# A change to a kernel

A Trainium2 kernel in raw Bass. Each change is traced through the code before it is run; then its result is given, and at the end why.

## The inputs

From the reference program:

~~~python
D_MODEL = 1024
BATCH = 1
SEQ = 1024
DEPTH = 1
DEC_BATCH = 8
DEC_SEQ = 8
PAST_LEN = 1024
PAGE_SIZE = 128
HEAD_DIM = 64
HEADS_PER_GROUP = 4
WINDOWS = (128, 512, 2048)
DILATIONS = (1, 4, 16)
N_GROUPS = len(WINDOWS)
N_ATTN_HEADS = N_GROUPS * HEADS_PER_GROUP
ATTN_WIDTH = N_ATTN_HEADS * HEAD_DIM
ATTN_OUT = HEADS_PER_GROUP * HEAD_DIM
ATTN_SCALE = HEAD_DIM ** -0.5
ROPE_THETA = 10000.0
CONV_WIDTH = 768
CONV_K = 3
IN_SPLITS = (ATTN_WIDTH, 2 * ATTN_WIDTH, 3 * ATTN_WIDTH,
             3 * ATTN_WIDTH + CONV_WIDTH, 3 * ATTN_WIDTH + 2 * CONV_WIDTH,
             3 * ATTN_WIDTH + 3 * CONV_WIDTH, 3 * ATTN_WIDTH + 3 * CONV_WIDTH + D_MODEL)
IN_WIDTH = 3 * ATTN_WIDTH + 3 * CONV_WIDTH + 2 * D_MODEL
N_KEYS = 128
N_EXPERTS = N_KEYS * N_KEYS
PEER_HEADS = 8
PEER_TOPK = 16
PEER_KEY_DIM = 256
PEER_BLOCK = 128
NORM_EPS = 1e-6
kernel_name = 'hybrid_dilated_swa_shortconv_peer_step'
_drawn_inputs = setup_inputs
def setup_inputs(seed: int = 0) -> dict:
    key = jax.random.key(seed)
    ks = iter(jax.random.split(key, 32))
    def nrm(shape, scale):
        return jax.random.normal(next(ks), shape, jnp.float32) * scale
    cache_len = [min(w, PAST_LEN) for w in WINDOWS]
    return {
        'x_prompt': nrm((BATCH, SEQ, D_MODEL), 1.0),
        'x_sample': nrm((DEC_BATCH, DEC_SEQ, D_MODEL), 1.0),
        'cache_kv0': nrm((DEPTH, DEC_BATCH, cache_len[0], 2, HEADS_PER_GROUP, HEAD_DIM), 1.0),
        'cache_kv1': nrm((DEPTH, DEC_BATCH, cache_len[1], 2, HEADS_PER_GROUP, HEAD_DIM), 1.0),
        'cache_kv2': nrm((DEPTH, DEC_BATCH, cache_len[2], 2, HEADS_PER_GROUP, HEAD_DIM), 1.0),
        'state_conv': nrm((DEPTH, DEC_BATCH, CONV_K - 1, CONV_WIDTH), 1.0),
        'c_prompt': nrm((BATCH, D_MODEL), 1.0),
        'c_sample': nrm((DEC_BATCH, D_MODEL), 1.0),
        'norm1_g': 1.0 + nrm((DEPTH, D_MODEL), 0.1),
        'norm2_g': 1.0 + nrm((DEPTH, D_MODEL), 0.1),
        'norm_f_g': 1.0 + nrm((D_MODEL,), 0.1),
        'w_ada': nrm((DEPTH, D_MODEL, 6 * D_MODEL), 0.5 * D_MODEL ** -0.5),
        'b_ada': nrm((DEPTH, 6 * D_MODEL), 0.02),
        'w_in': nrm((DEPTH, D_MODEL, IN_WIDTH), D_MODEL ** -0.5),
        'conv_w': nrm((DEPTH, CONV_K, CONV_WIDTH), CONV_K ** -0.5),
        'w_attn_o': nrm((DEPTH, ATTN_OUT, D_MODEL), ATTN_OUT ** -0.5),
        'w_conv_o': nrm((DEPTH, CONV_WIDTH, D_MODEL), CONV_WIDTH ** -0.5),
        'w_o': nrm((DEPTH, D_MODEL, D_MODEL), D_MODEL ** -0.5),
        'w_query': nrm((DEPTH, D_MODEL, PEER_HEADS * PEER_KEY_DIM), D_MODEL ** -0.5),
        'sub_keys': nrm((DEPTH, 2, N_KEYS, PEER_KEY_DIM // 2), (PEER_KEY_DIM // 2) ** -0.5),
        'expert_u': nrm((DEPTH, N_EXPERTS, D_MODEL), D_MODEL ** -0.5),
        'expert_v': nrm((DEPTH, N_EXPERTS, D_MODEL), PEER_HEADS ** -0.5),
    }
def setup_inputs(seed=0):
    import zlib
    import numpy as np
    out = dict(_drawn_inputs(seed))
    spreads = {}
    factors = {'cache_kv0': 4.717, 'cache_kv1': 4.689, 'cache_kv2': 6.475, 'norm2_g': 2.784}
    for name, (base, spread) in spreads.items():
        noise = np.random.default_rng([zlib.crc32(name.encode()), seed]).standard_normal(out[name].shape)
        drawn = base * np.exp(spread * noise) if base else spread * noise
        out[name] = __import__('jax').numpy.asarray(drawn.astype(out[name].dtype))
    for name, factor in factors.items():
        out[name] = (out[name] * factor).astype(out[name].dtype)
    return out
~~~

## The kernel

This version passes the check below. Parts that the changes do not touch are left out, as marked.

~~~python
from contextlib import ExitStack
import concourse.bass as bass
import numpy as np
from concourse import mybir
F32 = mybir.dt.float32
BF16 = mybir.dt.bfloat16
U32 = mybir.dt.uint32
ALU = mybir.AluOpType
ACT = mybir.ActivationFunctionType
AX = mybir.AxisListType.X
P = 128
D = 1024
# ... lines 13 to 15 left out
NEW = 8
# ... lines 17 to 19 left out
NT = PT + 1
PAST = 1024
HD = 64
# ... lines 23 to 36 left out
HEADS = 8
KEYS = 128
TOPK = 16
KD = 256
GELU = 2 * (2 / np.pi) ** 0.5
LOW = -3e38
# ... lines 43 to 50 left out
def constants():
    half = HD // 2
# ... lines 53 to 59 left out
    key = np.arange(P)[None, None, :]
# ... lines 61 to 101 left out
class Names:
# ... lines 103 to 110 left out
    def sb(self, name, shape, dt=F32):
        return self.ctx.enter_context(self.nc.sbuf_tensor(f"{self.name}_{name}", shape, dt))
    def ps(self, name, shape, dt=F32):
        return self.ctx.enter_context(self.nc.psum_tensor(f"{self.name}_{name}", shape, dt))
    def sem(self, name):
        self.spent.append(self.nc.alloc_semaphore(f"{self.name}_{name}"))
        return self.spent[-1]
    def sems(self, name, n):
        return [self.sem(f"{name}{i}") for i in range(n)]
# ... lines 120 to 124 left out
NQ = 1 + NSEQ
# ... lines 126 to 132 left out
def ada(nc, io, keep):
    with ExitStack() as ctx:
        n = Names(nc, ctx, "ada")
        W, NG = ADA_W, ADA_FIRST
        c, e, sc = n.sb("c", [NQ, D]), n.sb("e", [NQ, D]), n.sb("silu", [NQ, D])
# ... lines 138 to 140 left out
        w_in, ahead = n.sems("w_loaded", 2), n.sem("loaded_ahead")
# ... lines 142 to 145 left out
        def _(sp):
# ... lines 147 to 149 left out
            for g in range(NG):
# ... lines 151 to 153 left out
                if g == 0:
                    sp.dma_start(mod[:], io["b_ada"].broadcast_to([NQ, 6 * D])).then_inc(consts, 16)
                    sp.dma_start(gains[:, 0, :], io["norm1_g"].broadcast_to([NQ, D])).then_inc(consts, 16)
                    sp.dma_start(gains[:, 1, :], io["norm2_g"].broadcast_to([NQ, D])).then_inc(consts, 16)
# ... lines 158 to 181 left out
        def _(dve):
            dve.wait_ge(exp_done, 1)
            dve.tensor_scalar(e[:], e[:], 1.0, None, ALU.add).then_inc(silu_done, 1)
            dve.wait_ge(silu_done, 1)
            dve.reciprocal(sc[:], e[:]).then_inc(silu_done, 1)
            dve.wait_ge(silu_done, 2)
            dve.tensor_tensor(sc[:], sc[:], c[:], ALU.mult).then_inc(silu_done, 1)
# ... lines 189 to 191 left out
            for g in range(NG):
                dve.wait_ge(mm_done, g + 1)
                dve.tensor_tensor(mod[:, g * W:(g + 1) * W], psM[0:NQ, g % 2, :], mod[:, g * W:(g + 1) * W],
                                  ALU.add).then_inc(added, 1)
            dve.wait_ge(added, NG)
            dve.scalar_tensor_tensor(out=mod[:, D:2 * D], in0=mod[:, D:2 * D], scalar=1.0, in1=gains[:, 0, :],
                                     op0=ALU.add, op1=ALU.mult).then_inc(scaled, 1)
# ... lines 199 to 211 left out
def norm(nc, io, keep):
    with ExitStack() as ctx:
# ... lines 214 to 220 left out
        x_in, rows_in = n.sems("x_loaded", XR), n.sem("rows_loaded")
# ... lines 222 to 230 left out
        wa_in, mm_done, mod_added = n.sems("w_ada_loaded", 2), n.sem("mm"), n.sem("mod_added")
# ... lines 232 to 283 left out
        def _(dve):
            dve.wait_ge(rows_in, 64)
            for t in range(FT):
# ... lines 287 to 290 left out
                dve.scalar_tensor_tensor(out=m[0:R, t % 2, :], in0=x[0:R, t % XR, :], scalar=rs[0:R, t:t + 1],
                                         in1=gain[0:R, i, :], op0=ALU.mult, op1=ALU.mult).then_inc(scaled, 1)
# ... lines 293 to 295 left out
                dve.tensor_tensor(h[0:R, t % 2, :], m[0:R, t % 2, :], shift[0:R, i, :],
                                  ALU.add).then_inc(shifted, 1)
                for q in range(3 * t, min(3 * t + 3, NG2)):
                    at = (G0 + q) * W
                    dve.wait_ge(mm_done, q + 1)
                    dve.tensor_tensor(mod[:, at:at + W], psM[0:NQ, q % 2, :], mod[:, at:at + W],
                                      ALU.add).then_inc(mod_added, 1)
            dve.wait_ge(mod_added, NG2)
            dve.scalar_tensor_tensor(out=mod[:, 4 * D:5 * D], in0=mod[:, 4 * D:5 * D], scalar=1.0,
                                     in1=keep["gains"][:, 1, :], op0=ALU.add, op1=ALU.mult).then_inc(mod_scaled, 1)
# ... lines 306 to 322 left out
def qkv(nc, io, keep):
    with ExitStack() as ctx:
# ... lines 325 to 335 left out
        w_in, rope_in = n.sems("w_loaded", RING), n.sem("rope_loaded")
        z_done, m_done, rot_done = n.sem("z"), n.sem("m"), n.sem("rotated")
        v_kept, turned, kept = n.sem("v_kept"), n.sem("turned"), n.sem("kept")
        stored, v_stored = n.sems("stored", ROT), n.sem("v_stored")
# ... lines 340 to 417 left out
        def _(dve):
            dve.wait_ge(rope_in, 16)
            H = HD // 2
            for i in range(NR):
# ... lines 422 to 432 left out
                dve.tensor_tensor(a, z, cos, ALU.mult).then_inc(m_done, 1)
                dve.tensor_tensor(b[:, :, 0:H], z[:, :, H:HD], nsin, ALU.mult).then_inc(m_done, 1)
                dve.tensor_tensor(b[:, :, H:HD], z[:, :, 0:H], sin, ALU.mult).then_inc(m_done, 1)
# ... lines 436 to 440 left out
                dve.tensor_tensor(rot[0:R, i % ROT, :], m1[0:R, i % 2, :], m2[0:R, i % 2, :],
                                  ALU.add).then_inc(rot_done, 1)
# ... lines 443 to 460 left out
def attend(nc, io, keep):
    with ExitStack() as ctx:
# ... lines 463 to 476 left out
        qT, kT, V, oT, ident = keep["qT"], keep["kT"], keep["V"], keep["oT"], keep["ident"]
# ... lines 478 to 483 left out
        for it in range(NI):
# ... lines 485 to 501 left out
        def _(pe):
            def scores(it):
# ... lines 504 to 567 left out
        def _(dve):
            def top(it):
# ... lines 570 to 572 left out
                dve.tensor_scalar(nm[:, it:it + 1], mx[:, it:it + 1], -SCALE, None, ALU.mult).then_inc(negated, 1)
# ... lines 574 to 609 left out
def sampled(nc, io, keep):
    with ExitStack() as ctx:
# ... lines 612 to 622 left out
        k_in, v_in, mask_in = n.sems("k_loaded", 2), n.sems("v_loaded", QB), n.sem("mask_loaded")
        q_clear, q_set = n.sem("q_clear"), n.sems("q_set", QB)
# ... lines 625 to 679 left out
        def _(pe):
# ... lines 681 to 691 left out
            def scores(b):
# ... lines 693 to 755 left out
        def _(dve):
# ... lines 757 to 768 left out
            def top(r):
# ... lines 770 to 773 left out
                dve.tensor_tensor(S[:], psS[:, 0:SCOLS], mask[:], ALU.add).then_inc(masked, 1)
# ... lines 775 to 777 left out
                dve.tensor_scalar(nm[:, r:r + 1], mx[:, r:r + 1], -SCALE, None, ALU.mult).then_inc(negated, 1)
            def probs(r):
# ... lines 780 to 782 left out
                dve.tensor_scalar(pr[:], pr[:], rden[:, r:r + 1], None, ALU.mult).then_inc(normed, 1)
# ... lines 784 to 807 left out
            top(0)
# ... lines 809 to 813 left out
            top(1)
# ... lines 815 to 830 left out
class Link:
    def __init__(self, eng, sem):
        self.eng, self.sem, self.n = eng, sem, 0
    def __call__(self, ins):
        ins.then_inc(self.sem, 1)
        self.n += 1
    def wait(self):
        self.eng.wait_ge(self.sem, self.n)
TAIL = 2 + 2 * NSEQ
JOBS = NT * HEADS
WINDOW = 48
SEG = 3
SEGS_N = NT // SEG
# ... lines 844 to 849 left out
def width(s):
    return TOPK // 2 if s // HEADS == PS else TOPK
def rows_before(s):
    return TOPK * s - TOPK // 2 * min(max(s - PS * HEADS, 0), HEADS)
def tile_of_row(r):
    return next(t for t in range(NT) if r < rows_before(HEADS * (t + 1)))
def on_vector(s, k):
    return k in ((1, 3, 5, 7, 9, 11, 13, 15) if s < WINDOW else (2, 5, 8, 11, 14))
def added_by():
    on_pe, on_dve = {}, {}
    for s in range(JOBS):
# ... lines 861 to 864 left out
def item_of(j):
    t, h = divmod(j, HEADS)
    g, i = divmod(t, SEG)
    return (g * HEADS + h) * SEG + i
# ... lines 869 to 872 left out
def chain_order():
    order = [("state",)]
    for g in range(SEGS_N):
# ... lines 876 to 899 left out
        if g == SEGS_N - 1:
            order += [("tail", c) for c in range(2)]
        first, n = g * SEG * HEADS, SEG * HEADS
        for i in range(n + 2):
            if i == 2:
                order += [("turn", g, SEG - 1, c) for c in range(2)]
            order += [(name, first + i - lag) for lag, name in enumerate(("project", "turn_q", "score"))
# ... lines 907 to 918 left out
def weight_blocks():
    order = []
    for g in range(SEGS_N):
# ... lines 922 to 927 left out
        order += [("out", g, c) for c in range(len(OUT_COLS))] + [("wq", g, h) for h in range(HEADS)]
    parts, ready, seen = {"conv": 3, "mix": 4, "k": 3, "v": 3}, {}, [0] * WB
    for b, key in enumerate(order):
# ... lines 931 to 933 left out
def last_chain_of(key):
# ... lines 935 to 940 left out
        it = 2 * SEG * (j + 1) - 1
# ... lines 942 to 948 left out
    return "project", (g * HEADS + j) * SEG + SEG - 1
# ... lines 950 to 955 left out
class Pace:
    def __init__(self, program):
        self.program = program
        self.at = next(program, None)
    def up_to(self, n):
        while self.at is not None and self.at <= n:
            self.at = next(self.program, None)
def peer(nc, io, keep):
    with ExitStack() as ctx:
# ... lines 965 to 970 stand in the diff
        w, hT, oT, mT = n.sb("w", [P, WB, DC * M]), keep["hT"], keep["oT"], n.sb("mT", [P, DC, M])
        mask, identb = keep["mask"], keep["identb"]
        arena = n.sb("arena", [P, 7 * D])
        zT = arena[:, 0:CT * M].rearrange("p (j m) -> p j m", j=CT)
        at = CT * M
# ... lines 976 to 989 left out
        at = CT * M
# ... lines 991 to 997 left out
        flat = mT[:].rearrange("p j m -> p (j m)")
        qT_seg = flat[:, 0:6 * M].rearrange("p (j m) -> p j m", j=6)
        o = flat[:, 6 * M:6 * M + 2 * P].rearrange("p (s m) -> p s m", s=2)
# ... lines 1001 to 1003 left out
        rope = n.sb("rope", [P, SEG, 2 * HD])
        mx, nm, den, rden = n.sb("mx", [P, 5]), n.sb("nm", [P, 2]), n.sb("den", [P, 2, 5]), n.sb("rden", [P, 2])
        tailT = oT[0:TAIL].rearrange("p c m -> p (c m)")
# ... lines 1007 to 1020 stand in the diff
        sel = n.sb("sel", [P, 2, TOPK])
        nbest, eg, dg, rg = n.sb("nbest", [P, 1]), n.sb("eg", [P, TOPK]), n.sb("dg", [P, 1]), n.sb("rg", [P, 1])
        gates, idx = n.sb("gates", [P, 2, TOPK]), n.sb("idx", [P, 4, TOPK], U32)
        act_, g1, g2, g3, g4 = (n.sb(a, [P, TOPK]) for a in ("act", "g1", "g2", "g3", "g4"))
        coef = n.sb("coef", [P, 4, TOPK])
# ... lines 1026 to 1028 left out
        filled, emptied = n.sems("bank_filled", NB), n.sems("bank_emptied", NB)
        w_in = n.sems("w_loaded", WB)
        n_rows_in, n_x_in, n_squared, n_rooted, n_shifted = (
            n.sem("norm_rows_loaded"), n.sems("norm_x_loaded", 2), n.sem("norm_squared"), n.sem("norm_rooted"),
            n.sem("norm_shifted"))
        rope_in, rot_done, m_done = n.sem("rope_loaded"), n.sem("rotated"), n.sem("m")
        k_stored, v_stored, cache_stored = n.sems("k_stored", 2), n.sems("v_stored", 2), n.sems("cache_stored", 5)
        top_set, negated, expd, inverted, weighed = (
            n.sem("top_set"), n.sem("negated"), n.sem("exp"), n.sem("inverted"), n.sem("weighed"))
        mixed, rows_in, x_in = n.sem("mixed"), n.sem("rows_loaded"), n.sems("x_loaded", 2)
# ... lines 1039 to 1045 stand in the diff
        gelu_in, gelu_exp, coef_set, diag_set = n.sem("gelu_in"), n.sem("gelu_exp"), n.sem("coef_set"), n.sem("diag_set")
        gate_in, gainf_in, xf_in = n.sem("gate_loaded"), n.sem("gainf_loaded"), n.sem("xf_loaded")
        summed, gated, x2_done, f_squared, f_rooted, y_done, y_stored = (
            n.sem("summed"), n.sem("gated"), n.sem("x2"), n.sem("f_squared"), n.sem("f_rooted"),
            n.sem("y_done"), n.sem("y_stored"))
        own, folded, h2_raised = n.sem("own"), n.sem("folded"), n.sem("h2_raised")
        on_pe, on_dve = added_by()
        number = chain_order()
# ... lines 1054 to 1056 left out
        for key in number:
            cost += chain_cost(key)
            spent.append(cost)
        lead = number["score", item_of(2)]
        last_bg = len(number) - 1
        marks = [(0, lead)]
        marks += [(HEADS * SEG * g - 3, number["score", item_of(HEADS * SEG * g)]) for g in range(1, SEGS_N)]
        marks += [(HEADS * SEG * (SEGS_N - 1) + 3, last_bg)]
        def limit(s, f):
            clock = lambda a: rows_before(int(a)) + (a - int(a)) * width(min(int(a), JOBS - 1)) if a < JOBS else 1e9
            if s >= marks[-1][0]:
                return last_bg
            now = clock(s + f)
            (a, na), (b, nb) = next((m, k) for m, k in zip(marks, marks[1:]) if s < k[0])
            goal = spent[na] + (spent[nb] - spent[na]) * (now - clock(a)) / (clock(b) - clock(a))
            due = max(i for i, c in enumerate(spent) if c <= goal)
            return min(last_bg, max(na, due, number["score", item_of(min(s + 3, JOBS - 1))]))
        key_sets, t_slot = [[], [], []], {}
        for g in range(1, SEGS_N):
            for it, (hp, i, e) in enumerate(attended()):
                key_sets[g].append(key_blocks(real(SEG * g + i)))
# ... lines 1078 to 1080 left out
        for key in t_slot:
# ... lines 1082 to 1089 left out
        def caches(g, z):
            c, i = divmod(z, SEG)
# ... lines 1092 to 1095 left out
        for g in range(1, SEGS_N):
# ... lines 1097 to 1107 left out
        def wait_emptied(eng, key):
            eng.wait_ge(emptied[number[key] % NB], number[key] // NB + 1)
# ... lines 1110 to 1116 left out
        def _(sp):
# ... lines 1118 to 1170 left out
            def store_tile(t):
# ... lines 1172 to 1174 left out
                for i in range(P // R):
                    row = t * P + i * R
                    sp.dma_start(io["h2"][row:row + R, :], hrow[0:R, :]).then_inc(h_stored, 16)
# ... lines 1178 to 1180 left out
            sp.dma_start(qT[:, 0, :].rearrange("p (s d) -> p s d", s=2),
                         io["sub_keys"].rearrange("s k d -> k s d")).then_inc(const_in, 16)
            sp.dma_start(iota[:], io["iota"][:, 0:TOPK]).then_inc(const_in, 16)
            for g in range(SEGS_N):
# ... lines 1185 to 1215 left out
                if g == 0:
                    load_rows(sp, io, gate2[:], 0, 5 * D, gate_in)
                    sp.dma_start(gainf[:], io["norm_f_g"].broadcast_to([P, D])).then_inc(gainf_in, 16)
                if g + 1 < SEGS_N:
# ... lines 1220 to 1274 left out
        def _(pe):
# ... lines 1276 to 1334 left out
            def attend_to(g):
                items = attended()
                def scores(it):
# ... lines 1338 to 1472 left out
            def queries(g):
                first, count = g * SEG * HEADS, SEG * HEADS
                for i in range(count + 2):
# ... lines 1476 to 1497 left out
                    if i >= 2:
# ... lines 1499 to 1505 left out
                        last.then_inc(full(("score", it)), 1)
# ... lines 1507 to 1524 left out
            pace = Pace(background())
# ... lines 1526 to 1540 left out
        def _(act):
            def background():
# ... lines 1543 to 1546 left out
                for g in range(SEGS_N):
# ... lines 1548 to 1581 left out
                    if g == SEGS_N - 1:
# ... lines 1583 to 1591 left out
            def norm_root(g, i):
                yield number["score", (g - 1) * SEG * HEADS + 5 + 5 * i]
# ... lines 1594 to 1603 left out
            def keep_norm(g, i):
                for c in range(2):
                    key = ("nturn", g, i, c)
                    yield number[key]
                    if i == 0 and c == 0:
                        wait_filled(act, ("project", g * SEG * HEADS - 1))
# ... lines 1610 to 1612 left out
            def store_cache(g, z, kv, src):
                c, i = divmod(z, SEG)
# ... lines 1615 to 1618 left out
            def keep_in(g):
                for z in range(QC * SEG + 1):
                    c, i = divmod(z, SEG)
# ... lines 1622 to 1635 left out
                    if 0 < z <= 4 * SEG:
                        z1 = z - 1
                        c, i = divmod(z1, SEG)
# ... lines 1639 to 1656 left out
            def keep_attended(g):
# ... lines 1658 to 1696 left out
                def keep_oturn(pair):
                    hp, i = divmod(pair, SEG)
# ... lines 1699 to 1711 left out
            def root(g, i):
# ... lines 1713 to 1716 left out
                if t:
                    act.wait_ge(shifted, t)
                    act.wait_ge(h_stored, 16 * (t + (t > PS)))
                    wait_filled(act, ("turn",) + divmod(t - 1, SEG) + (1,))
# ... lines 1721 to 1734 left out
            def keep_queries(g):
                first, count = g * SEG * HEADS, SEG * HEADS
                for i in range(count + 2):
                    if g + 1 < SEGS_N and i in (8, 13, 18):
# ... lines 1739 to 1741 left out
                    if i < count:
# ... lines 1743 to 1748 left out
                        act.activation(qn[:, it % 2, :], bank(key)[:, 0:KD], ACT.Copy).then_inc(out_of(key), 1)
                    if 1 <= i <= count:
# ... lines 1751 to 1754 left out
                        if it >= 2:
                            wait_filled(act, ("score", it - 2))
                        act.activation(qT[:, it % 2, :], bank(key)[:, 0:K2], ACT.Copy).then_inc(out_of(key), 1)
                    if i >= 2:
                        it = first + i - 2
                        key = ("score", it)
# ... lines 1761 to 1778 stand in the diff
                    act.wait_ge(h2_raised, 2 * t)
                act.dma_start(h2[:], io["h2"][t * P:(t + 1) * P, :]).then_inc(h2_in, 16)
            def load_x1(t):
# ... lines 1782 to 1789 left out
            def raise_h2(t):
                act.wait_ge(h2_in, 16 * (t + 1))
                if t:
                    act.wait_ge(u_used, rows_before(HEADS * t))
                for c in range(2):
                    act.activation(psH[:, c * 512:(c + 1) * 512], h2[:, c * 512:(c + 1) * 512],
# ... lines 1796 to 1816 left out
                act.activation(rtf[0:R, :], ssf[0:R, :], ACT.Sqrt, bias=eps[0:R, :], scale=1.0 / D).then_inc(f_rooted, 1)
            act.wait_ge(eps_set, 1)
            act.wait_ge(sk_turned, 1)
            act.activation(skT[:].rearrange("p i k -> p (i k)"), psA[:, 0:2 * P], ACT.Copy).then_inc(sk_kept, 1)
# ... lines 1821 to 1835 stand in the diff
                    spread(s - 1)
                if s + 1 < JOBS:
                    gate_job(s + 1)
                pace.up_to(limit(s, 0.4))
# ... lines 1840 to 1849 left out
                pace.up_to(limit(s, 0.9))
                if s < JOBS:
                    act.wait_ge(gelu_in, s + 1)
                    act.activation(g4[:, 0:width(s)], g3[:, 0:width(s)], ACT.Exp, scale=-GELU).then_inc(gelu_exp, 1)
                if h == 0 and t:
                    final(t - 1)
            act.wait_ge(y_done, NT)
# ... lines 1857 to 1869 stand in the diff
                        yield from convolve(g, j)
                    if g:
                        n_it = len(attended())
                        yield from top(g, 0)
                        for it in range(n_it):
                            if it + 1 < n_it:
                                yield from top(g, it + 1)
                            yield from invert(g, it)
                    for j in range(DC):
                        yield from mix_up(g, j)
                    for i in range(SEG):
                        yield from add_x(g, i)
# ... lines 1882 to 1887 stand in the diff
                dve.wait_ge(n_rows_in, 32 * g)
                dve.wait_ge(n_rooted, q + 1)
                link(dve.reciprocal(rs, rt))
                link.wait()
                link(dve.scalar_tensor_tensor(out=hb[i], in0=x[:, i % 2, :], scalar=rs, in1=gain,
                                              op0=ALU.mult, op1=ALU.mult))
                link.wait()
                dve.tensor_tensor(hb[i], hb[i], shift, ALU.add).then_inc(n_shifted, 1)
            def rotate(g, z):
                c, i = divmod(z, SEG)
# ... lines 1898 to 1902 left out
                cos = rope[:, i:i + 1, 0:HD].broadcast_to([P, HB, HD])
                nsin = rope[:, i:i + 1, HD:HD + H].broadcast_to([P, HB, H])
                sin = rope[:, i:i + 1, HD + H:2 * HD].broadcast_to([P, HB, H])
# ... lines 1906 to 1913 left out
                link(dve.tensor_tensor(a, zz, cos, ALU.mult))
                link(dve.tensor_tensor(b[:, :, 0:H], zz[:, :, H:HD], nsin, ALU.mult))
                dve.tensor_tensor(b[:, :, H:HD], zz[:, :, 0:H], sin, ALU.mult).then_inc(out_of(key), 1)
                link.wait()
# ... lines 1918 to 1923 left out
                dve.tensor_tensor(rot[:, q % 3, :], m1[:, q % 2, :], m2[:, q % 2, :], ALU.add).then_inc(rot_done, 1)
            def top(g, it):
# ... lines 1926 to 1931 left out
                link.wait()
                link(dve.tensor_reduce(mx[:, 4:5], mx[:, 0:n_b], AX, ALU.max))
                link.wait()
                if q >= 2:
                    dve.wait_ge(expd, q - 1)
                dve.tensor_scalar(nm[:, it % 2:it % 2 + 1], mx[:, 4:5], -SCALE, None, ALU.mult).then_inc(negated, 1)
                dve.wait_ge(negated, q + 1)
            def invert(g, it):
# ... lines 1940 to 1944 left out
                link(dve.tensor_reduce(mx[:, 4:5], den[:, it % 2, 0:n_b], AX, ALU.add))
                link.wait()
                dve.reciprocal(rden[:, it % 2:it % 2 + 1], mx[:, 4:5]).then_inc(inverted, 1)
                dve.wait_ge(inverted, q + 1)
            def convolve(g, j):
# ... lines 1950 to 1968 left out
                for a, e in ((0, mp), (mp, m)):
                    if a == e:
                        continue
                    if a == 0:
                        U_ = lambda d: up[:, j % 2, 2 - d:2 - d + mp]
                        shape = lambda ap: ap
                    else:
                        U_ = lambda d: us[:, j % 2, :, 2 - d:2 - d + NEW]
                        shape = lambda ap: ap.rearrange("p (b i) -> p b i", i=NEW)
                    ins = dve.tensor_tensor(U_(0), shape(cg[:, j % 2, a:e]), shape(bank(c2)[:, a:e]), ALU.mult)
# ... lines 1979 to 1983 left out
                    link.wait()
                    link(dve.tensor_scalar(shape(y0[:, j % 2, a:e]), U_(2), tap[0], None, ALU.mult))
                    link.wait()
                    link(dve.scalar_tensor_tensor(out=shape(y1[:, j % 2, a:e]), in0=U_(1), scalar=tap[1],
                                                  in1=shape(y0[:, j % 2, a:e]), op0=ALU.mult, op1=ALU.add))
                    link.wait()
                    link(dve.scalar_tensor_tensor(out=shape(y0[:, j % 2, a:e]), in0=U_(0), scalar=tap[2],
                                                  in1=shape(y1[:, j % 2, a:e]), op0=ALU.mult, op1=ALU.add))
                    link.wait()
                    ins = dve.tensor_tensor(zT[:, j, a:e], y0[:, j % 2, a:e], bank(c0)[:, a:e], ALU.mult)
# ... lines 1994 to 1997 left out
                    if a == 0:
                        link(dve.tensor_copy(hist[:, j, :], up[:, j % 2, mp:mp + 2]))
                        if g == SEGS_N - 1:
# ... lines 2001 to 2004 left out
                link.wait()
            def mix_up(g, j):
                m = cols(g)
                yield number["mix", g, j, 3]
                for q in range(2):
# ... lines 2010 to 2012 left out
                    dve.tensor_tensor(br[:, j % 2, q, 0:m], sg[:, j % 2, q, 0:m], bank(key)[:, 0:m],
                                      ALU.mult).then_inc(out_of(key), 1)
                for q in range(2):
                    wait_emptied(dve, ("mix", g, j, 2 * q + 1))
                dve.tensor_tensor(mT[:, j, 0:m], br[:, j % 2, 0, 0:m], br[:, j % 2, 1, 0:m], ALU.add).then_inc(mixed, 1)
            def add_x(g, i):
# ... lines 2019 to 2024 left out
                for c, (a, e) in enumerate(OUT_COLS):
                    key = ("out", g, i, c)
                    wait_filled(dve, key)
                    dve.tensor_tensor(y[0:R, a:e], bank(key)[0:R, 0:e - a], gate[0:R, a:e], ALU.mult).then_inc(out_of(key), 1)
# ... lines 2029 to 2031 left out
                dve.tensor_tensor(x[0:R, t % 2, :], y[0:R, :], x[0:R, t % 2, :], ALU.add).then_inc(added, 1)
            def shift_tile(g, i):
                t = SEG * g + i
                R = rows_of(t)
                yield number["out", g, i + 1, 0] if i + 1 < SEG else number["project", g * SEG * HEADS]
                dve.wait_ge(rooted, t + 1)
                dve.wait_ge(rows_in, 48 * (g + 1 + (t >= PS)))
                link(dve.reciprocal(rs[0:R, :], rt[0:R, :]))
                link.wait()
                link(dve.scalar_tensor_tensor(out=hrow[0:R, :], in0=x[0:R, t % 2, :], scalar=rs[0:R, :],
                                              in1=gain[0:R, :], op0=ALU.mult, op1=ALU.mult))
# ... lines 2043 to 2066 stand in the diff
                yield
                link.wait()
                link(dve.max_index(pos[:, 0:8], best[:, 0:8], c))
                link(dve.match_replace(c2, best[:, 0:8], c, LOW))
                yield
                link.wait()
                link(dve.max(best[:, 8:16], c2))
                yield
                link.wait()
                dve.tensor_scalar(nbest[:, :], best[:, 0:1], -1.0, None, ALU.mult).then_inc(best_neg, 1)
                link(dve.max_index(pos[:, 8:16], best[:, 8:16], c2))
                yield
                link.wait()
                link(dve.tensor_scalar(ab[:, 0, :], pos[:, :], 4, None, ALU.logical_shift_right))
                link(dve.tensor_scalar(ab[:, 1, :], pos[:, :], 15, None, ALU.bitwise_and))
                yield
                link.wait()
                shape = [P, 2, TOPK, TOPK]
                link(dve.tensor_tensor(eq[:], ab[:].unsqueeze(3).broadcast_to(shape),
# ... lines 2086 to 2092 stand in the diff
                yield
                link.wait()
                if j >= 4:
                    dve.wait_ge(v_weighed, weighed_before(j - 3))
                E = width(j)
                parts = [(0, P, 0)] if E == TOPK else [(0, NS, 0), (NS, P, E)]
                for lo, hi, k in parts:
                    last = dve.scalar_tensor_tensor(out=idx[lo:hi, j % 4, 0:E], in0=sel[lo:hi, 0, k:k + E],
                                                    scalar=float(KEYS), in1=sel[lo:hi, 1, k:k + E],
                                                    op0=ALU.mult, op1=ALU.add)
                    if hi < P:
                        link(last)
                        link.wait()
# ... lines 2106 to 2110 left out
                link.wait()
                for lo, hi, k in parts:
                    last = dve.tensor_scalar(gates[lo:hi, j % 2, 0:E], eg[lo:hi, k:k + E], rg[lo:hi, :], None, ALU.mult)
                    if hi < P:
                        link(last)
                        link.wait()
                last.then_inc(gate_used, 1)
            def dot(s, k):
                t, r = s // HEADS, rows_before(s) + k
                if k == 0 and s % HEADS == 0:
                    dve.wait_ge(h2_raised, 2 * (t + 1))
                dve.wait_ge(u_in[r % U], 16 * (r // U + 1))
                dve.tensor_tensor_reduce(uring[:, r % U, :], uring[:, r % U, :], psH[:], 1.0, 0.0,
                                         ALU.mult, ALU.add, act_[:, k:k + 1]).then_inc(u_used, 1)
            def add_row(s, k):
                r = rows_before(s) + k
                a, t = on_dve[r], s // HEADS
# ... lines 2128 to 2130 left out
                if a == added_before(t * HEADS):
                    if t:
                        dve.wait_ge(f_squared, t)
                    dve.tensor_scalar(acc[:], vring[:, r % V, :], c, None, ALU.mult).then_inc(v_added, 1)
                else:
                    dve.wait_ge(v_added, a)
                    dve.scalar_tensor_tensor(out=acc[:], in0=vring[:, r % V, :], scalar=c, in1=acc[:],
                                             op0=ALU.mult, op1=ALU.add).then_inc(v_added, 1)
            def coefs(s):
# ... lines 2140 to 2142 left out
                link(dve.tensor_tensor(g1[:, 0:E], a, a, ALU.mult))
                link.wait()
                link(dve.tensor_scalar(g2[:, 0:E], g1[:, 0:E], 0.044715, 1.0, ALU.mult, ALU.add))
                link.wait()
                link(dve.tensor_tensor(g1[:, 0:E], g2[:, 0:E], a, ALU.mult))
                link.wait()
                dve.tensor_scalar(g3[:, 0:E], g1[:, 0:E], -50.0, None, ALU.max).then_inc(gelu_in, 1)
                dve.wait_ge(gelu_exp, s + 1)
                link(dve.tensor_scalar(g1[:, 0:E], g4[:, 0:E], 1.0, None, ALU.add))
                link.wait()
                link(dve.reciprocal(g2[:, 0:E], g1[:, 0:E]))
                link.wait()
                link(dve.tensor_tensor(g1[:, 0:E], g2[:, 0:E], a, ALU.mult))
                link.wait()
                if s >= 4:
                    dve.wait_ge(diag_set, weighed_before(s - 3))
                dve.tensor_tensor(coef[:, s % 4, 0:E], g1[:, 0:E], gates[:, s % 2, 0:E], ALU.mult).then_inc(coef_set, 1)
            def gather_up(t):
                R, end = rows_of(t), HEADS * (t + 1)
                dve.wait_ge(v_weighed, weighed_before(end))
                dve.wait_ge(v_added, added_before(end))
                dve.tensor_tensor(acc[:], psA[:], acc[:], ALU.add).then_inc(summed, 1)
                dve.wait_ge(summed, t + 1)
                dve.wait_ge(gate_in, 16 * (1 + (t >= PS) + (t > PS)))
                if t != PS:
                    dve.tensor_tensor(acc[:], acc[:], gate2[:], ALU.mult).then_inc(gated, 1)
                else:
                    dve.wait_ge(folded, 1)
                    dve.tensor_tensor(acc[0:R, :], psA[0:R, :], gate2[0:R, :], ALU.mult).then_inc(gated, 1)
                dve.wait_ge(gated, t + 1)
                dve.wait_ge(xf_in, 16 * (t + 1))
                dve.tensor_tensor(xf[0:R, :], acc[0:R, :], xf[0:R, :], ALU.add).then_inc(x2_done, 1)
            def finish(t):
# ... lines 2176 to 2178 left out
                link.wait()
                dve.wait_ge(gainf_in, 16)
                dve.scalar_tensor_tensor(out=xf[0:R, :], in0=xf[0:R, :], scalar=rsf[0:R, :], in1=gainf[0:R, :],
                                         op0=ALU.mult, op1=ALU.mult).then_inc(y_done, 1)
            link(dve.memset(hist[:], 0.0))
# ... lines 2184 to 2190 stand in the diff
            choosing = experts(1)
            for _ in range(RANKED):
                next(choosing)
            for s in range(JOBS + 1):
                t, h = divmod(s, HEADS)
                if h == 1 and t:
                    finish(t - 1)
                for k in range(TOPK):
                    if k <= NAMED_AT:
                        next(choosing, None)
                    if k == NAMED_AT:
                        for _ in choosing:
                            pass
                        choosing = experts(s + 2) if s + 2 < JOBS else iter(())
                    if TOPK - RANKED <= k:
                        next(choosing, None)
                    if s < JOBS and k < width(s):
                        dot(s, k)
                    if s and k < width(s - 1) and on_vector(s - 1, k):
                        add_row(s - 1, k)
                    pace.up_to(limit(s, k / TOPK))
                if s < JOBS:
                    coefs(s)
                if h == 0 and t:
                    gather_up(t - 1)
            finish(NT - 1)
def layer(nc, io):
    io["h2"] = nc.dram_tensor("h_before_experts", (NT * P, D), F32, kind="Internal").ap()
# ... lines 2219 to 2225 stand in the diff
        keep = {"ident": top.sb("ident", [P, P])}
        keep["mask"], keep["identb"] = top.sb("mask", [P, NMASK * P], BF16), top.sb("identb", [P, P], BF16)
        keep["hT"], keep["oT"] = top.sb("hT", [P, DC, SEG * P]), top.sb("oT", [P, 2, SEG * P])
        with ExitStack() as front:
# ... lines 2230 to 2236 left out
            with ExitStack() as prompt:
# ... lines 2238 to 2246 left out
                keep["qT"] = p.sb("qT", [P, 6, PS * P])
# ... lines 2248 to 2252 left out
def kernel(x_prompt, x_sample, cache_kv0, cache_kv1, cache_kv2, state_conv, c_prompt, c_sample, norm1_g, norm2_g,
# ... lines 2254 to 2268 left out
    io = {k: nc.dram_tensor(f"in_{k}", v.shape, F32, kind="ExternalInput").ap() for k, v in a.items()}
    io["cache"] = [io[f"cache{g}"] for g in range(GROUPS)]
    outs = []
    def output(shape):
        outs.append(f"out_{len(outs)}")
        return nc.dram_tensor(outs[-1], shape, F32, kind="ExternalOutput").ap()
# ... lines 2275 to 2279 left out
    io["mod"] = nc.dram_tensor("mod_rows", (1 + NSEQ, 6 * D), F32, kind="Internal").ap()
    io["x1"] = nc.dram_tensor("x_after_mixing", (TOK, D), F32, kind="Internal").ap()
# ... lines 2282 to 2286 left out
~~~

## The check

Each version is built for the chip and then run in the instruction-level simulator with its race detector on. The run must end, and the outputs must be finite and agree with the reference within bounds. A version can fail by a data race, a semaphore race, a deadlock, NaN or inf, wrong values, a read of memory that it has not written, or a refusal by the build. The simulator fills memory that was never written with NaN and refuses most reads of bytes that still belong to an earlier tile. The race detector takes semaphore waits and drains, with what follows from them, as order. Queue order serves between TensorE's matmuls and transposes, except in the row-tile case below; on another engine it does not order a compute instruction's write after an earlier compute instruction's read, whatever the distance. It also counts as data races, when nothing orders them, two engines on one PSUM bank and 32-partition quadrant, reads included; two matmuls from different row tiles of one tiling mode into one bank and quadrant; and two Pool instructions in which different Q7 cores both read or both write the same 16 partitions, the cores being counted from each operand's start partition. A wait on an engine's compute instruction covers its earlier compute instructions. Most reads of SBUF or PSUM bytes last written under another tensor's name are refused, padding included.

## Change 1, to the kernel above

~~~diff
--- before.py
+++ after.py
@@ -965,6 +965,7 @@
         n = Names(nc, ctx, "peer")
         U, V, K2 = 9, 8, 2 * KEYS
         DG = 12
+        RANKS = SEG * HEADS
         M = SEG * P
         ident, iota = keep["ident"], n.sb("iota", [P, TOPK])
         skT = n.sb("skT", [P, 2, P])
@@ -1007,14 +1008,15 @@
         stT, hist, tail = n.sb("stT", [P, CT, RS]), n.sb("hist", [P, CT, 2]), n.sb("tail", [P, CT, TAIL])
         norm_small = n.sb("norm_small", [P, 3])
         ss, rt, rs = (norm_small[:, i:i + 1] for i in range(3))
-        qn, qT, sc_out = n.sb("qn", [P, 2, K2]), n.sb("qT", [P, 2, K2]), n.sb("sc_out", [P, 2, K2])
+        sc_out = n.sb("sc_out", [P, 2, K2])
+        qn, qT = (flat[:, 2 * i * K2:2 * (i + 1) * K2].rearrange("p (s m) -> p s m", s=2) for i in range(2))
         uring, vring = n.sb("uring", [P, U, D]), n.sb("vring", [P, V, D])
-        h2, sc = n.sb("h2", [P, D]), n.sb("sc", [P, 2, K2])
+        h2 = n.sb("h2", [P, D])
         diag = n.sb("diag", [P, DG, P])
         xf, acc, gate2, gainf = (n.sb(a, [P, D]) for a in ("xf", "acc", "gate2", "gainf"))
         small = n.sb("small", [P, 4])
         eps, ssf, rtf, rsf = (small[:, i:i + 1] for i in range(4))
-        v12, i12 = n.sb("v12", [P, 2, TOPK]), n.sb("i12", [P, 2, TOPK], U32)
+        v12, i12 = n.sb("v12", [P, RANKS, 2, TOPK]), n.sb("i12", [P, RANKS, 2, TOPK], U32)
         best, pos, ab = n.sb("best", [P, TOPK]), n.sb("pos", [P, TOPK], U32), n.sb("ab", [P, 2, TOPK], U32)
         eq = n.sb("eq", [P, 2, TOPK, TOPK])
         sc2, cand = eq[:, 0].rearrange("p a b -> p (a b)"), eq[:, 1]
@@ -1039,7 +1041,7 @@
         added, squared, rooted, shifted = n.sem("added"), n.sem("squared"), n.sem("rooted"), n.sem("shifted")
         x1_stored, h_stored, tail_kept, tail_stored = (
             n.sem("x1_stored"), n.sem("h_stored"), n.sem("tail_kept"), n.sem("tail_stored"))
-        sc_stored, sc_in, h2_in = n.sems("sc_stored", 2), n.sems("sc_loaded", 2), n.sem("h2_loaded")
+        ranked, h2_in = n.sem("ranked"), n.sem("h2_loaded")
         best_neg, gate_exp, gate_used = n.sem("best_neg"), n.sem("gate_exp"), n.sem("gate_used")
         named, u_in, u_used = n.sem("named"), n.sems("u_in", U), n.sem("u_used")
         v_in, v_weighed, v_added = n.sems("v_in", V), n.sem("v_weighed"), n.sem("v_added")
@@ -1761,18 +1763,8 @@
                         yield number[key]
                         wait_filled(act, key)
                         if it >= 2:
-                            act.wait_ge(sc_stored[it % 2], 16 * (it // 2))
+                            act.wait_ge(ranked, it - 1)
                         act.activation(sc_out[:, it % 2, :], bank(key)[:, 0:K2], ACT.Copy).then_inc(out_of(key), 1)
-                        wait_emptied(act, key)
-                        h, j = divmod(i - 2, SEG)
-                        act.dma_start(io["scores"][(SEG * g + j) * HEADS + h],
-                                      sc_out[:, it % 2, :]).then_inc(sc_stored[it % 2], 16)
-            def load_scores(j):
-                it = item_of(j)
-                act.wait_ge(sc_stored[it % 2], 16 * (it // 2 + 1))
-                if j >= 2:
-                    act.wait_ge(named, j - 1)
-                act.dma_start(sc[:, j % 2, :], io["scores"][j]).then_inc(sc_in[j % 2], 16)
             def load_h2(t):
                 act.wait_ge(h_stored, 16 * (t + 1 + (t >= PS)))
                 if t:
@@ -1821,15 +1813,11 @@
             pace = Pace(background())
             pace.up_to(lead)
             load_h2(0)
-            load_scores(0)
-            load_scores(1)
             load_x1(0)
             raise_h2(0)
             gate_job(0)
             for s in range(JOBS + 1):
                 t, h = divmod(s, HEADS)
-                if s + 2 < JOBS:
-                    load_scores(s + 2)
                 if h == 0 and 0 < t < NT:
                     raise_h2(t)
                 if s:
@@ -1857,13 +1845,11 @@
             store_y(NT - 1)
         @block.vector
         def _(dve):
-            link = Link(dve, own)
+            link, chosen = Link(dve, own), []
             def background():
                 wait_emptied(dve, ("state",))
                 for g in range(SEGS_N):
                     if g:
-                        for i in range(SEG):
-                            yield from norm_shift(g, i)
                         for z in range(4 * SEG):
                             yield from rotate(g, z)
                     for j in range(CT):
@@ -1882,6 +1868,31 @@
                         if i:
                             yield from shift_tile(g, i - 1)
                     yield from shift_tile(g, SEG - 1)
+                    for i in range(SEG * HEADS):
+                        yield from rank(g * SEG * HEADS + i)
+                        if g + 1 < SEGS_N and i in (5, 10, 15):
+                            yield from norm_shift(g + 1, i // 5 - 1)
+            def rank(it):
+                a, top, at = sc_out[:, it % 2, :], v12[:, it % RANKS], i12[:, it % RANKS]
+                half = [a[:, i * KEYS:(i + 1) * KEYS] for i in range(2)]
+                yield number["score", it]
+                assert it < RANKS or chosen.index(it - RANKS) >= 0
+                wait_emptied(dve, ("score", it))
+                link.wait()
+                for i in range(2):
+                    link(dve.max(top[:, i, 0:8], half[i]))
+                link.wait()
+                for i in range(2):
+                    link(dve.max_index(at[:, i, 0:8], top[:, i, 0:8], half[i]))
+                link.wait()
+                for i in range(2):
+                    link(dve.match_replace(half[i], top[:, i, 0:8], half[i], LOW))
+                link.wait()
+                for i in range(2):
+                    link(dve.max(top[:, i, 8:16], half[i]))
+                link.wait()
+                link(dve.max_index(at[:, 0, 8:16], top[:, 0, 8:16], half[0]))
+                dve.max_index(at[:, 1, 8:16], top[:, 1, 8:16], half[1]).then_inc(ranked, 1)
             def norm_shift(g, i):
                 yield number["score", (g - 1) * SEG * HEADS + 5 + 5 * i]
                 q = SEG * (g - 1) + i
@@ -2043,24 +2054,13 @@
                 link.wait()
                 dve.tensor_tensor(hrow[0:R, :], hrow[0:R, :], shift[0:R, :], ALU.add).then_inc(shifted, 1)
             def experts(j):
-                t, h = divmod(j, HEADS)
-                sj = sc[:, j % 2, :]
-                def halves(f):
-                    for i in range(2):
-                        f(i, sj[:, i * KEYS:(i + 1) * KEYS], sc2[:, i * KEYS:(i + 1) * KEYS])
-                    yield
-                    link.wait()
-                dve.wait_ge(sc_in[j % 2], 16 * (j // 2 + 1))
-                yield from halves(lambda i, a, b: link(dve.max(v12[:, i, 0:8], a)))
-                def second(i, a, b):
-                    link(dve.max_index(i12[:, i, 0:8], v12[:, i, 0:8], a))
-                    link(dve.match_replace(b, v12[:, i, 0:8], a, LOW))
-                yield from halves(second)
-                yield from halves(lambda i, a, b: link(dve.max(v12[:, i, 8:16], b)))
-                yield from halves(lambda i, a, b: link(dve.max_index(i12[:, i, 8:16], v12[:, i, 8:16], b)))
+                it = item_of(j)
+                top, at = v12[:, it % RANKS], i12[:, it % RANKS]
+                dve.wait_ge(ranked, it + 1)
+                link.wait()
                 c, c2 = cand.rearrange("p a b -> p (a b)"), sc2
-                link(dve.tensor_tensor(cand, v12[:, 0, :].unsqueeze(2).broadcast_to([P, TOPK, TOPK]),
-                                       v12[:, 1:2, :].broadcast_to([P, TOPK, TOPK]), ALU.add))
+                link(dve.tensor_tensor(cand, top[:, 0, :].unsqueeze(2).broadcast_to([P, TOPK, TOPK]),
+                                       top[:, 1:2, :].broadcast_to([P, TOPK, TOPK]), ALU.add))
                 yield
                 link.wait()
                 link(dve.max(best[:, 0:8], c))
@@ -2086,7 +2086,8 @@
                                        iota[:].unsqueeze(1).unsqueeze(1).broadcast_to(shape), ALU.is_equal))
                 yield
                 link.wait()
-                link(dve.tensor_tensor(eq[:], eq[:], i12[:].unsqueeze(2).broadcast_to(shape), ALU.mult))
+                link(dve.tensor_tensor(eq[:], eq[:], at.unsqueeze(2).broadcast_to(shape), ALU.mult))
+                chosen.append(it)
                 yield
                 link.wait()
                 link(dve.tensor_reduce(sel[:], eq[:], AX, ALU.add))
@@ -2184,7 +2185,7 @@
             link.wait()
             pace = Pace(background())
             pace.up_to(lead)
-            RANKED, NAMED_AT = 9, 5
+            RANKED, NAMED_AT = 5, 5
             dve.wait_ge(const_in, 32)
             for _ in experts(0):
                 pass
@@ -2219,7 +2220,6 @@
     io["x1"] = nc.dram_tensor("x1_rows", (NT * P, D), F32, kind="Internal").ap()
     io["kT"] = nc.dram_tensor("keys_turned", (6, P, SEQ), F32, kind="Internal").ap()
     io["vd"] = nc.dram_tensor("value_rows", (PT, P, AW), F32, kind="Internal").ap()
-    io["scores"] = nc.dram_tensor("key_scores", (JOBS, P, 2 * KEYS), F32, kind="Internal").ap()
     with ExitStack() as whole:
         Names.spent = []
         top = Names(nc, whole, "keep")
~~~

### Trace

1. Hunks in order.
 - `RANKS = SEG * HEADS` is 24.
 - `qn` and `qT` become views of `flat`, columns 0:512 and 512:1024 of `mT`. `sc` goes. `v12` and `i12` gain 24 slots.
 - The semaphores `sc_stored` and `sc_in` go; `ranked` comes.
 - ScalarE's score step waits on `ranked` and loses its `wait_emptied`, its store and `load_scores`.
 - The VectorE background loses `norm_shift` at the head of a segment and gains `rank`, with `norm_shift(g + 1, ...)` among the ranks.
 - `experts` loses its four `halves` stages, reads a slot and appends to `chosen`.
 - `RANKED` goes from 9 to 5. The DRAM tensor `scores` goes.

2. Space. `v12` and `i12` each go from 128 to 3072 bytes per partition, which adds 5888. `qn`, `qT` and `sc` each held 2048, so 6144 go. The net is 256 bytes less.

3. Does the alias of `qn`/`qT` onto `mT` collide? `qT_seg` is columns 0:2304 and `mT` is read by the "out" matmuls. ScalarE writes `qn` after a "project" bank is filled, and a wait on PE covers the earlier "out" reads. The next segment's writes into these columns follow later PE banks ("rturn", "mix"), which cover the score matmuls reading `qT`. The `sub_keys` load goes into `qT[:, 0, :]`; ScalarE waits `sk_turned` before its background starts, so the PE transpose precedes any "mix" bank that lets VectorE write `mT`. The PE lines themselves are left out. The tensor name is the same, `mT`. Closed.

4. `sc_out`: ScalarE writes slot `it % 2` after `act.wait_ge(ranked, it - 1)`, that is, after `rank(it - 2)`. For `it` = 2 it waits for 1, and `rank(0)` is the first increment. The increment sits on the last `max_index`, and a wait on it covers the earlier reads and the in-place `match_replace`. In the other direction `wait_emptied(dve, ("score", it))` orders the copy before the reads. Inside `rank`, each stage that reads or overwrites the previous stage's bytes stands behind `link.wait()`. Closed.

5. Slots of `v12`/`i12`. `rank(24)` rewrites slot 0, last read by job 0. The marks put score 24 at s = 21, when jobs 0 to 21 have been appended to `chosen`. Jobs 22 and 23 are items 20 and 23; their slots return with items 44 and 47, and the `item_of(s + 3)` floor reaches item 45 at s = 28. For the last segment item 71 needs job 47, appended in loop 46, while item 71 is due near s = 51. So the assert holds. The reads are linked and `link.wait()` opens `rank`, so the write after read is ordered.

6. Does `experts(j)` wait for a `rank` that VectorE has not yet issued? At loop s the limit is at least score `item_of(s + 3)`, and `experts(s + 2)` starts at k = 11. For s = 4 the floor is item 21 already; where the item falls back (job 8 is item 1) the ranks are long issued. Before the loop, `lead` covers item 6, enough for jobs 0, 1 and 2. Closed.

7. With `RANKED` = 5 the five calls at k = 11..15 run cand, max, index/replace, second max and `best_neg`. So `best_neg` for job s+1 is issued in loop s-1, as with nine calls and four more stages. `gate_job(s + 1)` on ScalarE does not wait for loop s of VectorE here. `link.wait()` after `ranked` orders the new write of `cand` after the previous job's read of `eq`.

8. `norm_shift(g + 1, 0)` comes after `rank(5)` and needs `norm_rooted`, which ScalarE's i = 8 step appears to give (the call is left out). ScalarE has by then done score 5, and its next, score 6, needs only `rank(4)`. The trips at 10 and 15 behave alike.

9. Now the pacing between the two engines. `rank` yields `number["score", it]` and then waits at once for ScalarE to have emptied that same key. VectorE calls `pace.up_to(limit(s, k / TOPK))`, the last at k = 15, fraction 0.9375. ScalarE calls it at 0.4 and 0.9 only. After 0.9 it executes `act.wait_ge(gelu_in, s + 1)`. `gelu_in` is raised in `coefs(s)`, which VectorE issues after its k = 15 pace. Question: can a score key be due between 0.9 and 0.9375? If so, VectorE stands in `rank` waiting for a score that ScalarE takes only in loop s+1, and ScalarE stands on `gelu_in`. Neither moves.

10. The fractions up to 0.875 are safe from this: k ≤ 6 is served by ScalarE's call at 0.4, and k = 7..14 by its call at 0.9. The floor `item_of(s + 3)` is constant within a loop, so ScalarE reaches it too. Only keys due by cost matter.

11. Last stretch: marks (45, score 48) and (51, last_bg). The chain from i = 3 to i = 23 adds project, turn_q and score, then the tail adds one turn_q and two scores (if the left-out lines add no key there). With C the cost of one i, the n-th score after 48 is due at x = 6n / (21 + δ) jobs past 45, with δ = (turn_q + 2·score) / C. The floor gives 3 items per job and this gives about 3.5, so late in each loop the due term rules: at s = 50 the floor is item 63, while cost gives about 69.

12. `chain_cost` is left out, so weights must be tried. By streamed columns: project 8 × 256 = 2048, turn_q 256, score 256; δ = 0.3 and x(21) = 126 / 21.3 = 5.915. That is s = 50, fraction 0.915, inside the window: item 69. By matmul count (8, 2, 2), δ = 0.5: x(14) = 84 / 21.5 = 3.907, inside again. With equal costs, δ = 1: x(7) = 42 / 22 = 1.909, inside. With project alone the multiples of 2/7 never fall in it. So most natural weights give a hit here, and segments 0 and 1 bring further scores, each with its own chance.

13. Did the earlier form have this dependence? Its score copy was stored by ScalarE and loaded by `load_scores(s + 2)`, so VectorE's background waited for no score copy; its experts did, two jobs later. `mix_up` yields at part 3, which leaves a key of slack if the gates are the even parts. The lag is zero for the 72 new ranks.

14. Operands: `max`, `max_index` and `match_replace` work on fp32 SBUF halves of 128; the in-place `match_replace` overlaps exactly, and the Trainium skill does not say that this is refused. The broadcasts `top[:, 1:2, :]` and `at.unsqueeze(2)` have the shapes used before. No fault found.

15. Weighing: memory order, slots, space and operands close. The one fault found is the wait cycle at k = 15, which depends on the unseen `chain_cost` but is met under the natural weights. It would leave VectorE in `rank` and ScalarE on `gelu_in`. The forecast is a deadlock, with a pass as the alternative if no score falls due in the window.

Verdict before the run: it deadlocks (chance of passing: 33 in 100).

### Result

The version deadlocked.

~~~text
DeadlockException: Deadlock detected!
simulate(): machine quiescent with 26 timeline(s) still parked — deadlock:
  Core 0: DVE waits for ACT, ACT waits for DVE.
  Core 0: DVE is stuck at I-26353 (EventSemaphore, just before kernel.py:1883): peer_bank_emptied0 (Sem110) is 92 and must be >= 93. ACT I-20188 (Activation, kernel.py:1767) would add 1, but comes 17 instructions after I-20161, where ACT is stuck; 78 more instructions would add to it.
  Core 0: ACT is stuck at I-20161 (Activation, kernel.py:1841): pe
~~~

## Trying a fix

Step 9: VectorE needs 93 on `peer_bank_emptied0`, at 92, from ScalarE's score copy (line 1767), 17 instructions past the stuck line-1841 activation; its cut wait is likely `gelu_in`. Capping VectorE at ScalarE's 0.9 cures it without asking PE to fill more before `gelu_in`.

~~~diff
--- before.py
+++ after.py
@@ -2210,5 +2210,5 @@
                     if s and k < width(s - 1) and on_vector(s - 1, k):
                         add_row(s - 1, k)
-                    pace.up_to(limit(s, k / TOPK))
+                    pace.up_to(limit(s, min(k / TOPK, 0.9)))
                 if s < JOBS:
                     coefs(s)
~~~

Both engines now reach exactly `limit(s, 0.9)` before the `gelu_in` handshake, so every copy a rank needs precedes ScalarE's stop. The `item_of(s + 3)` floor is unchanged, and ranks only come later, so the slot assert keeps holding. The risk is PE, whose left-out pacing may want a bank emptied by VectorE beyond 0.9, or a race hidden behind the deadlock. A pass is likelier than not. Chance of passing: 77 in 100.

The patched version passed the check.

The passing run confirms that capping VectorE at 0.9 cures the wait cycle in the simulator; the patched version was not run on a chip. It adds no semaphore and keeps the change. It gives up the background keys due between 0.9 and 0.9375 before `coefs(s)`. Raising ScalarE's 0.9 call to 0.9375 would have asked PE to fill more before `gelu_in`. The remark on PE rested on left-out lines, and neither was tested alone.

## Why change 1 failed

The code's issue order decides the case: an engine's last pace before a handshake must serve every key that the other engine needs before raising it. Before the change, scores went through DRAM, and VectorE's background waited directly on no score copy. A chip would hang too: the Trainium skill's PSUM page makes ScalarE and VectorE queues strict FIFO, so neither could pass its wait.

The trace in hindsight. The forecast was right, and by the right cause. Step 9 decided it, and step 10 narrowed it to the one call that the patched version changes. The figures recount: 5888 against 6144 bytes, items 20 and 23 for jobs 22 and 23, 126 / 21.3 = 5.915, 84 / 21.5 = 3.907, 42 / 22 = 1.909.

Step 12 rested on guessed weights, since `chain_cost` is left out. The result settles that a key that ScalarE's 0.9 call does not serve fell due, but not which score: the awaited count gives key number 92 * `NB`, and `NB` is left out. Step 13's "waited for no score copy" holds only of direct waits: the earlier background already waited on `norm_rooted` in `norm_shift`, and the printed yields of `norm_shift` and of ScalarE's `norm_root` name the same score key, so an indirect dependence of this kind was there for those few keys. Step 13's remark on the gates of `mix_up`, step 3's PE reads and step 8's root call also rested on left-out lines.

To carry over. When a change makes one engine's paced background wait on another engine's copy of the same key, compare the last pace fraction of both engines in each loop, and check what the slower one waits for before its next pace call.
